# A change to a kernel

A Trainium2 kernel in raw Bass. Each change is traced through the code before it is run; then its result is given, and at the end why.

## The inputs

From the reference program:

~~~python
D_MODEL = 1024
BATCH = 1
SEQ = 1024
DEPTH = 2
DEC_BATCH = 8
DEC_SEQ = 8
PAST_LEN = 4096
PAGE_SIZE = 128
F32 = jnp.float32
EPS = 1e-6
N_EVEN = (DEPTH + 1) // 2
N_ODD = DEPTH // 2
GLA_HEADS = 4
GLA_DK = 64
GLA_DV = 128
GLA_RANK = 16
GLA_TAU = 16.0
GLA_CHUNK = 64
GLA_QK = GLA_HEADS * GLA_DK
GLA_VW = GLA_HEADS * GLA_DV
MLA_HEADS = 8
MLA_NOPE = 64
MLA_ROPE = 32
MLA_V = 64
MLA_QK = MLA_NOPE + MLA_ROPE
MLA_VW = MLA_HEADS * MLA_V
Q_LORA = 384
KV_LORA = 256
ROPE_THETA = 10000.0
Q_BLOCK = 128
EVEN_SPLITS = (GLA_QK, GLA_QK, GLA_VW, GLA_VW, GLA_RANK, Q_LORA, KV_LORA, MLA_ROPE, MLA_VW)
EVEN_IN = sum(EVEN_SPLITS)
EVEN_MIX = GLA_VW + MLA_VW
D_RNN = 1280
RNN_BLOCKS = 10
RNN_BW = D_RNN // RNN_BLOCKS
CONV_W = 4
LRU_C = 8.0
kernel_name = 'hybrid_gla_mla_rglru_step'
~~~

The reference program's inputs, by name, type and shape:

~~~text
x_prompt: float32 [1, 1024, 1024]
x_sample: float32 [8, 8, 1024]
state_gla: float32 [1, 8, 4, 64, 128]
cache_ckv: float32 [1, 320, 128, 256]
cache_kr: float32 [1, 320, 128, 32]
state_rglru_h: float32 [1, 8, 1280]
state_rglru_conv: float32 [1, 8, 3, 1280]
page_table: int32 [8, 32]
ln_even: float32 [1, 1024]
w_in_even: float32 [1, 1024, 2736]
gla_w_f2: float32 [1, 16, 256]
gla_b_f: float32 [1, 256]
gla_out_norm: float32 [1, 128]
mla_q_norm: float32 [1, 384]
mla_kv_norm: float32 [1, 256]
mla_w_uq: float32 [1, 384, 768]
mla_w_ukv: float32 [1, 256, 1024]
mla_qh_norm: float32 [1, 96]
mla_kh_norm: float32 [1, 96]
w_out_even: float32 [1, 1024, 1024]
ln_odd: float32 [1, 1024]
w_in_odd: float32 [1, 1024, 2560]
conv_w: float32 [1, 4, 1280]
conv_b: float32 [1, 1280]
rg_w_a: float32 [1, 10, 128, 128]
rg_b_a: float32 [1, 1280]
rg_w_x: float32 [1, 10, 128, 128]
rg_b_x: float32 [1, 1280]
rg_lambda: float32 [1, 1280]
w_out_odd: float32 [1, 1280, 1024]
~~~

## The kernel

This version passes the check below. Parts that the changes do not touch are left out, as marked.

~~~python
from contextlib import ExitStack
import itertools
import numpy as np
import concourse.bass as bass
from concourse import mybir
F32 = mybir.dt.float32
F32R = mybir.dt.float32r
I32 = mybir.dt.int32
ALU = mybir.AluOpType
ACT = mybir.ActivationFunctionType
X = mybir.AxisListType.X
EPS = 1e-6
# ... lines 13 to 19 left out
PT = SEQ // P
TILES = PT + 1
# ... lines 22 to 28 left out
QW = HG * DK
# ... lines 30 to 48 left out
def rows(t):
    return P if t < PT else NS
# ... lines 51 to 68 left out
        self.dve_steps = Steps(self.sem("dve_steps"))
# ... lines 70 to 137 left out
def split_high(act, high, whole):
    return act.activation(high, whole, ACT.Copy)
def split_low(dve, low, whole, high):
    return dve.tensor_tensor(low, whole, high.bitcast(F32), ALU.subtract)
def norm_project_even(c, d, src, constants_of, xh, xl, gla_in, qm, km, et):
# ... lines 143 to 151 left out
    with ExitStack() as ctx:
# ... lines 153 to 191 left out
        before = {u: n for n, (u, _, _) in enumerate(spilled)}
# ... lines 193 to 203 left out
        with nc.Block() as block:
# ... lines 205 to 388 left out
            def _(act):
# ... lines 390 to 397 left out
                def norm(t):
# ... lines 399 to 401 left out
                    act.activation(xn[t % 2][0:rows(t), :], xs[t % NX][0:rows(t), :], ACT.Copy,
# ... lines 403 to 416 left out
                def keep_v(t):
# ... lines 418 to 422 left out
                    act.activation(v[:, t, :], pz[t % 2][:, 0, :], ACT.Copy).then_inc(kept, 1)
# ... lines 424 to 460 left out
                for u, (b, i) in enumerate(units):
# ... lines 462 to 473 left out
                    elif b == Q:
# ... lines 475 to 477 left out
                        act.activation(dst[:, 0:2 * third].rearrange("p (a n) -> p a n", a=2), z[:, 0:2, 0:third],
                                       ACT.Copy, scale=scale)
                        act.activation(dst[:, 2 * third:], z[:, 2, 0:TOK - 2 * third], ACT.Copy, scale=scale)\
# ... lines 481 to 491 left out
                    else:
# ... lines 493 to 501 left out
                        if i < PT:
                            act.activation(dst, z[:, 0, 0:w], ACT.Silu if b == GA else ACT.Copy).then_inc(kept, 1)
# ... lines 504 to 510 left out
                        if (b, i) == (GA, 0):
                            act.wait_ge(fa_turned, TILES)
                            step(act, act.activation(fa[:, 0:SEQ], fat[0], ACT.Copy))
                            act.activation(fa[:, SEQ:], fat[1], ACT.Copy).then_inc(fa_kept, 1)
# ... lines 515 to 522 left out
def gla(c, d, big, ga, v, qk, qm, km, et, cqk, lat, wuq):
    first_sem = len(c.own)
    nc = c.nc
    with ExitStack() as ctx:
# ... lines 527 to 531 left out
        k_tok = c.sb(ctx, "k_tok", [P, 2, QW])
        S = c.sb(ctx, "S", [P, 4, 2, DV])
# ... lines 534 to 540 left out
        pa, pk = [z[:, 0:2, :] for z in pak], pak[0][:, 2:4, :].rearrange("p a n -> p (a n)")
# ... lines 542 to 544 left out
        a_kept, inter_made = c.sem("a_kept"), c.sem("gla_inter_made")
        k_made, k_kept = c.sem("k_made"), c.sem("k_kept")
        u_made, s_made = c.sem("u_made"), c.sem("s_made")
# ... lines 548 to 550 left out
        state_out = c.shared("gla_state_out")
        wq_in = c.shared("mla_wq_in")
        q_zeroed, ga_scaled = c.sem("q_zeroed"), c.sem("ga_scaled")
        tile_in = [c.sem(f"gla_tile_in{i}") for i in range(3)]
        o_summed, o_rooted = c.sem("o_summed"), c.sem("o_rooted")
        latents_squared = c.sem("latents_squared")
        NC = NCH + NB
        def out_of(t):
            return pos[:, t % 2, :, 0:2 * DV].rearrange("p a (i n) -> p a i n", i=2)
        def turned_of(t):
            return pos[:, t % 2, 0, :].rearrange("p (h n) -> p h n", h=HG)
        def heads_of(ap):
            return ap.rearrange("p (i a) n -> p a i n", a=2)
        with nc.Block() as block:
            @block.sync
            def _(sp):
                for dst, name in ((cm, "gla_causal"), (cms, "gla_causal_s"), (rm, "gla_rows")):
                    sp.dma_start(dst[:, :], d[name]).then_inc(masks_in, 16)
                for t in range(TILES):
                    r = rows(t)
                    sp.dma_start(ga[0:r, t, :], d["ga"][cols(t), :]).then_inc(tile_in[t // 3], 16)
                    sp.dma_start(cqk[0:r, t, :], d["cqk"][cols(t), :]).then_inc(tile_in[t // 3], 16)
                sp.dma_start(S0[:, :, :, :], d["state_gla"]).then_inc(gla_in, 16)
                for part in tile_in:
                    sp.wait_ge(part, 96)
                sp.dma_start(wuq[:, :, :], d["mla_w_uq"].rearrange("(k p) n -> p k n", p=P)).then_inc(wq_in, 16)
                sp.dma_start(d["kr_p"].rearrange("(t p) n -> p t n", p=P), cqk[:, 0:PT, QL + KVL:]).then_inc(state_out, 16)
                sp.dma_start(d["kr_s"], cqk[0:NS, PT, QL + KVL:]).then_inc(state_out, 16)
                sp.wait_ge(s_made, 2 * NC)
                sp.dma_start(d["gla_state"][:, 0], S[:, NCH % 4, :, :]).then_inc(state_out, 16)
                sp.dma_start(d["gla_state"][:, 1:], S0[:, :, :, :]).then_inc(state_out, 16)
            @block.tensor
            def _(pe):
                def scores(t):
                    if t >= 1:
                        pe.wait_ge(k_kept, t)
                    for h in range(HG):
                        w = HALVES[h % 2]
                        mm = pe.matmul(pa[h % 2][0:rows(t), h // 2, 0:rows(t)], km[w, h // 2, cols(t)],
                                       qm[w, h // 2, cols(t)], start=True, stop=True)
                    for i in range(2):
                        mm = pe.transpose(pk[0:rows(t), i * P:(i + 1) * P], qk[:, 2 + i, cols(t)],
                                          c.ident[:, :])
                    mm.then_inc(k_made, 1)
                def updates(t):
                    pe.wait_ge(k_kept, t + 1)
                    for par in range(2):
                        n = 2 * t + par
                        if n >= 2:
                            pe.wait_ge(s_made, 2 * (n - 1))
                        s = slice(par * CH, par * CH + CH)
                        for h in range(HG):
                            w = HALVES[h % 2]
                            mm = pe.matmul(pu[n % 2][w, h // 2, :], k_tok[s, t % 2, h * DK:(h + 1) * DK],
                                           v[s, t, h * DV:(h + 1) * DV], start=True, stop=True)
                        mm.then_inc(u_made, 1)
                def turn(t):
                    pe.wait_ge(o_done, t + 1)
                    for h in range(HG):
                        mm = pe.transpose(turned_of(t)[:, h, 0:rows(t)], o[0:rows(t), t % 2, h * DV:(h + 1) * DV],
                                          c.ident[0:rows(t), 0:rows(t)])
                    mm.then_inc(x_made, 1)
                scores(0)
                updates(0)
                for t in range(PT):
                    scores(t + 1)
                    po = out_of(t)
                    pe.wait_ge(a_kept, t + 1)
                    if t >= 2:
                        pe.wait_ge(x_kept, t - 1)
                    for h in range(HG):
                        pe.matmul(po[:, h % 2, h // 2, :], a_sb[:, t % 2, h, :], v[:, t, h * DV:(h + 1) * DV],
                                  start=(h < 2), stop=True, skip_group_check=True)
                    pe.wait_ge(s_made, 2 * (2 * t + 1))
                    for par in range(2):
                        n = 2 * t + par
                        if n:
                            for i in range(2):
                                for a, w in enumerate(HALVES):
                                    mm = pe.matmul(po[HALVES[par], a, i, :],
# ... lines 631 to 640 stand in the diff
                pe.wait_ge(x_kept, PT - 1)
                pe.wait_ge(gla_in, 16)
                for i in range(2):
                    for b in range(NB):
                        for a, w in enumerate(HALVES):
                            mm = pe.matmul(po[0:NS, a, i, :], qz[w, i, b, :], S0[w, b, i, :],
                                           start=(i == 0 and b == 0), stop=True, skip_group_check=True)
                mm.then_inc(inter_made, 1)
                pe.wait_ge(inter_made, 1)
                for h in range(HG):
                    mm = pe.matmul(po[0:NS, h % 2, h // 2, :], a_sb[0:NS, PT % 2, h, 0:NS], v[0:NS, PT, h * DV:(h + 1) * DV],
                                   start=False, stop=True, skip_group_check=True)
                mm.then_inc(o_made, 1)
                turn(PT - 1)
                pe.wait_ge(zk_made, 1)
                for b in range(NB):
                    n = NCH + b
                    pe.wait_ge(s_made, 2 * (n - 1))
                    for h in range(HG):
                        w = HALVES[h % 2]
                        mm = pe.matmul(pu[n % 2][w, h // 2, :], kz[:, b, h * DK:(h + 1) * DK],
                                       v[0:NS, PT, h * DV:(h + 1) * DV], start=True, stop=True)
                    mm.then_inc(u_made, 1)
                turn(PT)
            @block.gpsimd
            def _(pool):
                pool.memset(qz[:, :, :, :], 0.0).then_inc(q_zeroed, 1)
                def gates(t):
                    g4 = ga[0:rows(t), t, :].rearrange("p (h n) -> p h n", h=HG)
                    pool.wait_ge(tile_in[t // 3], 96)
                    pool.tensor_tensor(g4, g4, over(c.out_norm[0:rows(t), :], 1, HG), ALU.mult).then_inc(ga_scaled, 1)
                gates(0)
                gates(1)
                for t in range(TILES):
                    if t + 2 < TILES:
                        gates(t + 2)
                    r = r4[0:rows(t), t, :]
                    pool.wait_ge(o_summed, t + 1)
                    c.pool_steps(pool, pool.tensor_scalar(r, r, EPS, None, ALU.add))
                    c.inverse_root(pool, r).then_inc(o_rooted, 1)
                pool.wait_ge(latents_squared, 1)
                c.pool_steps(pool, pool.tensor_scalar(lat[:, 0:PT, 0:2], lat[:, 0:PT, 0:2], EPS, None, ALU.add))
                c.pool_steps(pool, pool.tensor_scalar(lat[0:NS, PT:, 0:2], lat[0:NS, PT:, 0:2], EPS, None, ALU.add))
                for m in (lat[:, 0:PT, 0:2], lat[0:NS, PT:, 0:2]):
                    c.pool_steps(pool, pool.tensor_tensor(m, m, over(c.mhalf[0:m.shape[0], :], 1, m.shape[1])
# ... lines 686 to 693 stand in the diff
                        c.act_steps(act, act.activation(csq[0:r, 0:b - a], cqk[0:r, t, a:b], ACT.Square,
                                                        scale=n ** -0.5, accum_out=lat[0:r, t, i:i + 1]))
                    if t == PT:
                        act.sem_inc(latents_squared, 1)
                    act.wait_ge(o_made, t + 1)
                    if t >= 1:
                        act.wait_ge(o_summed, t)
                    act.activation(sq[0:r, :].rearrange("p (a n) -> p a n", a=2),
                                   pos[0:r, t % 2, :, 0:2 * DV], ACT.Square,
                                   scale=DV ** -0.5).then_inc(o_squared, 1)
                    if t >= 1:
                        act.wait_ge(x_made, t)
                        act.activation(big[:, 0:4, cols(t - 1)], turned_of(t - 1), ACT.Copy).then_inc(x_kept, 1)
                act.wait_ge(x_made, TILES)
                act.activation(big[:, 0:4, cols(PT)], turned_of(PT)[:, :, 0:NS], ACT.Copy).then_inc(x_kept, 1)
            @block.vector
            def _(dve):
                step = c.dve_steps
                dve.wait_ge(masks_in, 48)
                def keep(t):
                    r = rows(t)
                    dve.wait_ge(k_made, t + 1)
                    if t >= 2:
                        dve.wait_ge(o_made, t - 1)
                    mask = cm if t < PT else cms
                    step(dve, dve.scalar_tensor_tensor(out=a_sb[0:r, t % 2, 0:HG:2, 0:r], in0=pa[0][0:r, :, 0:r],
                                                       scalar=3e38, in1=over(mask[0:r, :], 1, 2),
                                                       op0=ALU.min, op1=ALU.mult))
# ... lines 722 to 730 stand in the diff
                        dve.wait_ge(s_made, 2 * n)
                    if NCH > n >= 4:
                        dve.wait_ge(o_made, (n - 4 + 1) // 2 + 1)
                    for i in range(2):
                        if n == 0:
                            dve.tensor_copy(S[:, 1, i, :], pu[0][:, i, :]).then_inc(s_made, 1)
                            continue
                        old = S[:, n % 4, i, :] if n < NCH else S0[:, n - NCH, i, :]
                        new = S[:, (n + 1) % 4, i, :] if n < NCH else old
                        dve.scalar_tensor_tensor(out=new, in0=old, scalar=et[:, i, n:n + 1],
                                                 in1=pu[n % 2][:, i, :], op0=ALU.mult, op1=ALU.add)\
                           .then_inc(s_made, 1)
                def sums(t):
                    r = rows(t)
                    dve.wait_ge(o_squared, t + 1)
                    dve.tensor_reduce(r4[0:r, t, :], sq[0:r, :].rearrange("p (h n) -> p h n", h=HG), X, ALU.add)\
                       .then_inc(o_summed, 1)
                def finish(t):
                    r = rows(t)
                    dve.wait_ge(o_rooted, t + 1)
                    dve.wait_ge(ga_scaled, t + 1)
                    if t >= 2:
                        dve.wait_ge(x_made, t - 1)
                    ov = heads_of(o[0:r, t % 2, :].rearrange("p (h n) -> p h n", h=HG))
                    step(dve, dve.tensor_tensor(ov, out_of(t)[0:r],
                                                over(r4[0:r, t, :].rearrange("p (a i) -> p a i", a=2), 3, DV), ALU.mult))
                    dve.tensor_tensor(o[0:r, t % 2, :], o[0:r, t % 2, :], ga[0:r, t, :], ALU.mult).then_inc(o_done, 1)
                keep(0)
                state(0)
                state(1)
                for t in range(PT):
                    keep(t + 1)
                    if t >= 1:
                        finish(t - 1)
                    sums(t)
                    if t == 0:
                        dve.wait_ge(q_zeroed, 1)
                        for b in range(NB):
                            last = dve.tensor_copy(qz[:, :, b, b * NT:(b + 1) * NT],
                                                   qk[:, 0:2, SEQ + b * NT:SEQ + (b + 1) * NT])
                        last.then_inc(z_made, 1)
                    if t + 1 < PT:
                        state(2 * t + 2)
                        state(2 * t + 3)
                dve.wait_ge(gla_in, 16)
                dve.wait_ge(k_kept, TILES)
                for b in range(NB):
                    last = dve.tensor_scalar(kz[:, b, :], k_tok[0:NS, PT % 2, :], rm[:, b:b + 1], None, ALU.mult)
                last.then_inc(zk_made, 1)
                finish(PT - 1)
                sums(PT)
                dve.wait_ge(o_made, TILES)
                for b in range(NB):
                    state(NCH + b)
                finish(PT)
    c.retire(first_sem)
def rotate(dve, step, out, x, a, b, rot, each=False):
    n, h = x.shape[1], ROPE // 2
    def r(lo, hi):
        return rot[:, :, lo:hi] if each else over(rot[:, lo:hi], 1, n)
    step(dve, dve.tensor_tensor(a, x, r(0, ROPE), ALU.mult))
    step(dve, dve.tensor_tensor(b[:, :, 0:h], x[:, :, h:], r(ROPE, ROPE + h), ALU.mult))
    step(dve, dve.tensor_tensor(b[:, :, h:], x[:, :, 0:h], r(ROPE + h, 2 * ROPE), ALU.mult))
    return dve.tensor_tensor(out, a, b, ALU.add)
def mla_heads(c, d, cqk, lat, QT, QS, KT, VB, wuq):
    first_sem = len(c.own)
    nc = c.nc
    with ExitStack() as ctx:
        wukv = c.sb(ctx, "wukv", [P, 2, HM * (NOPE + VD)])
        cT = c.sb(ctx, "cT", [P, 2, 5, P])
        q = c.sb(ctx, "q", [P, 2, HM, QKD])
        k = c.sb(ctx, "k", [P, 2, HM, QKD])
        sqq = c.sb(ctx, "sqq", [P, HM, QKD])
        sqk = c.sb(ctx, "sqk", [P, HM, NOPE])
        rqk = c.sb(ctx, "rqk", [P, 2, 2, HM])
        krr = c.sb(ctx, "krr", [P, TILES, ROPE])
        ta = c.sb(ctx, "ta", [P, HM, ROPE])
        tb = c.sb(ctx, "tb", [P, HM, ROPE])
        pt = c.ps(ctx, "mla_pt", [P, HM, P])
        pq = c.ps(ctx, "mla_pq", [P, 2, 512])
# ... lines 811 to 824 left out
        with nc.Block() as block:
# ... lines 826 to 893 left out
            def _(act):
                act.wait_ge(state_out, 64)
                def latents(t):
# ... lines 897 to 899 left out
                    act.activation(cT[:, t % 2, :, 0:rows(t)], pt[:, 0:5, 0:rows(t)], ACT.Copy).then_inc(ct_kept, 1)
                def heads(t):
                    act.wait_ge(q_turned, t + 1)
                    act.activation(QT[:, :, cols(t)] if t < PT else QS[:, :, :], ph[0:QKD, :, 0:rows(t)], ACT.Copy)\
                       .then_inc(QT_kept, 1)
                    if t < PT:
                        act.wait_ge(k_turned, t + 1)
                        act.activation(KT[:, :, cols(t)], pt[0:QKD, :, 0:rows(t)], ACT.Copy).then_inc(KT_kept, 1)
                latents(0)
                for t in range(TILES):
# ... lines 910 to 917 left out
                    act.activation(four(q[0:r, t % 2]), pq4, ACT.Copy)
# ... lines 919 to 921 left out
                    if t < PT:
                        act.activation(VB[0:r, t, :].rearrange("p (a h w) -> p a h w", a=2, w=VD),
                                       kv4(r)[:, :, :, NOPE:], ACT.Copy)
                    act.activation(four(sqk[0:r, :, :]), kv4(r)[:, :, :, 0:NOPE], ACT.Square, scale=QKD ** -0.5)
                    act.activation(four(k[0:r, t % 2, :, 0:NOPE]), kv4(r)[:, :, :, 0:NOPE], ACT.Copy).then_inc(kv_kept, 1)
# ... lines 927 to 977 left out
def prompt_attention(c, d, big, QT, KT, VB, gbT, wk):
# ... lines 979 to 1005 left out
    with ExitStack() as ctx:
# ... lines 1007 to 1034 left out
        with nc.Block() as block:
# ... lines 1036 to 1103 left out
            def _(act):
                for n, (i, h) in enumerate(units):
# ... lines 1106 to 1116 left out
                    for at in parts[n]:
                        if at % 2 == 0:
                            _, lo, hi = order[at]
                            act.wait_ge(turned, at + 1)
                            act.activation(prT[:, n % 4, lo:hi, :], pt[at % 2][:, 0:hi - lo, :], ACT.Copy).then_inc(kept_act, 1)
# ... lines 1122 to 1181 left out
def page_queries(c, d, QS, wk, new, WQ, qhl, QR, M, ACC, table, rotp, cp, kr, pages_in):
    first_sem = len(c.own)
    nc = c.nc
    with ExitStack() as ctx:
# ... lines 1186 to 1197 left out
        with nc.Block() as block:
# ... lines 1199 to 1236 left out
            def _(act):
                act.dma_start(new.mask.rearrange("p a n -> p (a n)"), d["new_mask"]).then_inc(mask_in, 16)
                act.activation(new.cks, c.cks[:, :], ACT.Copy)
                act.activation(new.rks[:, :], c.rks[:, :], ACT.Copy)
                for half in range(2):
                    act.wait_ge(keys_turned, half + 1)
                    act.activation(wkT[:, half * 8:half * 8 + 8, :], p4[0:NOPE, half * 8:half * 8 + 8, :], ACT.Copy)\
                       .then_inc(keys_kept, 1)
                act.wait_ge(latents_turned, 1)
                act.activation(new.ckT, pc[:, 0:2, :], ACT.Copy)
                act.activation(new.krT, pc[0:ROPE, 2, :], ACT.Copy)
                act.wait_ge(zeroed, 1)
                act.wait_ge(queries_turned, 1)
                for g in range(GP):
                    w = slice(g * ROPE, (g + 1) * ROPE)
                    act.activation(QR[w, :, g, :].rearrange("p b (h q) -> p b h q", h=HM),
                                   pr[w, :].rearrange("p (h b q) -> p b h q", h=HM, b=NB), ACT.Copy)
                act.wait_ge(parts_made, 1)
                act.activation(WQ[:, 1].rearrange("p k s a n -> p (k s a) n")[:, :, 0:HM // 2 * NOPE],
                               WQ[:, 0].rearrange("p k s a n -> p (k s a) n")[:, :, 0:HM // 2 * NOPE], ACT.Copy)
# ... lines 1257 to 1282 left out
def paged(c, d, WQ, qhl, QR, M, ACC, table, rotp, cp, kr, pages_in, w_first, of_batch, new):
# ... lines 1284 to 1305 left out
    with ExitStack() as ctx:
# ... lines 1307 to 1323 left out
        pk = [c.ps(ctx, f"pg_k{i}", [P, 2, 512]) for i in range(2)]
# ... lines 1325 to 1339 left out
        def spread_in(b):
            return po[:, P:P + HQ] if b < NB - 1 else pk[0][:, 0, 0:HQ]
        def ended(p):
            return [(b, p - NPG * (b + 1)) for b in range(NB) if 0 <= p - NPG * (b + 1) < LAST]
        with nc.Block() as block:
# ... lines 1345 to 1390 left out
            def _(pe):
# ... lines 1392 to 1411 left out
                def expand(p):
# ... lines 1413 to 1418 left out
                    for a in range(2):
                        for m, (w, s) in enumerate(((ch, 0), (ch, 1), (cl, 0))):
                            for k in range(2):
                                mm = pe.matmul(pk[p % 2][:, a, 0:WIDE + HQ // 2], w[:, p % CS, k, :], WQ[:, b % 2, k, s, a, :],
# ... lines 1423 to 1498 left out
            def _(act):
                def keep_keys(g):
                    act.wait_ge(kr_turned, g + 1)
                    if g >= 2:
                        act.wait_ge(roped, g - 1)
                    act.activation(krT[:, g % 2, :], turned_keys, ACT.Copy).then_inc(krT_kept, 1)
                def high(p):
# ... lines 1506 to 1508 left out
                    act.activation(ch[:, p % CS, :, :], pc[p % 2][:, :, :], ACT.Copy).then_inc(high_kept, 1)
                def squares(p):
# ... lines 1511 to 1514 left out
                    act.activation(sq[:, p % 2, :, :].rearrange("p (a h) w -> p a (h w)", a=2), pk[p % 2][:, :, 0:WIDE],
# ... lines 1516 to 1520 left out
                    act.activation(s1[:, b % 2, l, :].rearrange("p (a n) -> p a n", a=2), pk[p % 2][:, :, WIDE:WIDE + HQ // 2],
                                   ACT.Copy).then_inc(scores_kept, 1)
                def after(b, l):
# ... lines 1524 to 1530 left out
                    if l == AT["keep"]:
# ... lines 1532 to 1534 left out
                        act.activation(av[:, :], po[:, 0:KVL + 1], ACT.Copy).then_inc(values_kept, 1)
                high(0)
                high(1)
                for p in range(NPAGES + LAST):
                    if p + 2 < NPAGES:
                        if p == 2:
                            keep_keys(0)
                        if p % GP == 2:
                            keep_keys(p // GP + 1)
# ... lines 1544 to 1703 left out
def finish_even(c, d, big, wk, ACC, w, w_first, residual, result, gain, first):
# ... lines 1705 to 1708 left out
    with ExitStack() as ctx:
# ... lines 1710 to 1724 left out
        py = [c.ps(ctx, f"out0_py{i}", [P, 2, 512]) for i in range(2)]
# ... lines 1726 to 1738 left out
        with nc.Block() as block:
# ... lines 1740 to 1833 left out
            def _(act):
# ... lines 1835 to 1846 left out
                for t in range(TILES):
# ... lines 1848 to 1857 left out
                    act.activation(xn[0:r, :], y[0:r, t % 2, :], ACT.Copy, scale=ri[0:r, t:t + 1]).then_inc(normed, 1)
# ... lines 1859 to 1914 left out
def rglru_and_out(c, d, xh, xl, x, yT, first, w8, w, residual, result):
    nc = c.nc
    HIST = CW - 1
    with ExitStack() as ctx:
# ... lines 1919 to 1946 left out
        u_made, g_made, gate_made, gates = c.sem("u_made_o"), c.sem("g_made"), c.sem("gate_made"), c.sem("gates")
# ... lines 1948 to 1977 left out
        with nc.Block() as block:
# ... lines 1979 to 2054 left out
            def _(pe):
                with pe.Fori(0, RB // 2) as i:
                    for s in range(2):
                        n = 2 * i + s
                        for z, kept, made in ((0, u_kept, u_made), (1, g_kept, g_made)):
# ... lines 2060 to 2116 left out
            def _(act):
# ... lines 2118 to 2127 left out
                def block_of(i, s, then=False):
                    n = 2 * i + s
                    act.wait_ge(u_made, n + 1)
                    act.wait_ge(y_made, n + 2)
                    act.activation(us[:, :, HIST:], pz[0][:, 2, last:last + NS].rearrange("p (b q) -> p b q", b=NB), ACT.Copy)\
                       .then_inc(prep, 1)
                    act.activation(two_thirds(up[:, HIST:]), pz[0][:, 0:2, 0:third], ACT.Copy)
                    act.activation(up[:, HIST + 2 * third:], pz[0][:, 2, 0:last], ACT.Copy).then_inc(u_kept, 1)
# ... lines 2136 to 2307 left out
        both = outer.enter_context(ExitStack())
# ... lines 2309 to 2459 left out
~~~

## The check

Each version is built for the chip and then run in the instruction-level simulator with its race detector on. The run must end, and the outputs must be finite and agree with the reference within bounds. A version can fail by a data race, a semaphore race, a deadlock, NaN or inf, wrong values, a read of memory that it has not written, or a refusal by the build. The simulator fills memory that was never written with NaN and refuses most reads of bytes that still belong to an earlier tile.

## Change 1, to the kernel above

~~~diff
--- before.py
+++ after.py
@@ -631,10 +631,10 @@
                                                    qk[w, i, t * P + par * CH:t * P + par * CH + CH],
                                                    S[w, n % 4, i, :], start=False, stop=True, skip_group_check=True)
                     mm.then_inc(o_made, 1)
+                    if t + 1 < PT:
+                        updates(t + 1)
                     if t >= 1:
                         turn(t - 1)
-                    if t + 1 < PT:
-                        updates(t + 1)
                 pe.wait_ge(a_kept, PT + 1)
                 pe.wait_ge(z_made, 1)
                 po = out_of(PT)
@@ -686,8 +686,16 @@
                                                           .broadcast_to(list(m.shape)), ALU.pow))
             @block.scalar
             def _(act):
+                def keep_keys(t):
+                    act.wait_ge(k_made, t + 1)
+                    if t >= 2:
+                        act.wait_ge(u_made, 2 * (t - 1))
+                    act.activation(k_tok[0:rows(t), t % 2, :], pk[0:rows(t), :], ACT.Copy).then_inc(k_kept, 1)
+                keep_keys(0)
                 for t in range(TILES):
                     r = rows(t)
+                    if t + 1 < TILES:
+                        keep_keys(t + 1)
                     act.wait_ge(tile_in[t // 3], 96)
                     for i, (a, b) in enumerate(((0, QL), (QL, QL + KVL), (QL + KVL, QL + KVROW))):
                         n = (QL, KVL, QKD)[i]
@@ -722,9 +730,6 @@
                     dve.scalar_tensor_tensor(out=a_sb[0:r, t % 2, 1:HG:2, 0:r], in0=pa[1][0:r, :, 0:r], scalar=3e38,
                                              in1=over(mask[0:r, :], 1, 2), op0=ALU.min, op1=ALU.mult)\
                        .then_inc(a_kept, 1)
-                    if t >= 2:
-                        dve.wait_ge(u_made, 2 * (t - 1))
-                    dve.tensor_copy(k_tok[0:r, t % 2, :], pk[0:r, :]).then_inc(k_kept, 1)
                 def state(n):
                     dve.wait_ge(u_made, n + 1)
                     if n:
~~~

### Trace

1. The hunks, in diff order.
- PE loop: `updates(t + 1)` moves ahead of `turn(t - 1)`. Touches pu, k_tok, u_made, k_kept, s_made, o_done and x_made.
- ScalarE: new `keep_keys(t)` reads PSUM pk, writes `k_tok[0:r, t % 2, :]`, waits k_made and u_made, and increments k_kept. It is called once before the loop and then one tile ahead.
- VectorE `keep(t)`: loses its u_made wait, the copy pk → k_tok, and the k_kept increment. It keeps the reads of pa[0] and pa[1] and the a_kept increment.

2. PE reorder, for t = 0, 1 and 7. At t=0, `updates(1)` waits `k_kept` ≥ 2, then s_made ≥ 2 and ≥ 4. The s_made counts come from state(0) and state(1), which need u_made 1 and 2 from `updates(0)`. k_kept 2 is `keep_keys(1)`, run by ScalarE at the top of its t=0 trip after k_made 2, which `scores(1)` has already issued. At t=1, `updates(2)` wants k_kept 3 (ScalarE trip 1, after `scores(2)`) and s_made up to 8, from state(3). State(3) ends VectorE trip 0, whose `sums(0)` needs o_squared 1, hence o_made 1, already given in PE trip 0. `turn(0)` then follows. At t=7 no update is issued and `turn(6)` runs. Is there a cycle? ScalarE's `x_made` ≥ t comes after its own `keep_keys(t + 1)`, and `turn(t - 1)` needs only keys already kept. No cycle appears.

3. The wait on k_tok reuse. `keep_keys(2)` writes slot 0 after `act.wait_ge(u_made, 2 * (t - 1))` = 2, so both products of `updates(0)` have read the slot. `keep_keys(8)` waits u_made 14, which covers `updates(6)`, the last reader of slot 0. The final kz reader has `dve.wait_ge(k_kept, TILES)` ahead of it. The moved copy of the keys is ordered at its destination. ScalarE may read PSUM and write SBUF, and both operands are [r, 256], so the operand is legal.

4. The source of that copy. `pa, pk = [z[:, 0:2, :] for z in pak], pak[0][:, 2:4, :]...`: pk and pa[0] are parts of one tensor. pk is copied whole into a k_tok row of QW = 4·64 = 256, so its inner width is 128. Two slots of pa[0] plus two of pk give 512 fp32 words, which is 2048 bytes. The declaration is left out, but 512 fp32 words laid together are one bank if it is fp32 and bank-aligned.
Can the two engines read it together? `keep(0)` on VectorE starts after `dve.wait_ge(k_made, t + 1)` and reads `pa[0][0:r, :, 0:r]`. `keep_keys(0)` on ScalarE starts after `act.wait_ge(k_made, t + 1)`. Both are released by the same increment on the same partitions, and no wait stands between them. The Trainium skill's PSUM page says that VectorE and ScalarE accesses to one bank and quadrant at once collide, read against read and disjoint columns included. Before the change both reads sat on VectorE's queue. The suspicion stays open as a failure.

5. The other duty of k_kept. `scores(t)` begins `pe.wait_ge(k_kept, t)` and then overwrites pa[0], pa[1] and pk. In the old code the k_kept increment came from the VectorE copy issued after both pa reads, so that wait stood behind them. Now k_kept 1 comes from ScalarE alone.
Is there another wait that orders `scores(1)` after `keep(0)`'s reads of pa? PE issues `scores(0)`, `updates(0)` (k_kept ≥ 1), then `scores(1)` (k_kept ≥ 1). `pe.wait_ge(a_kept, t + 1)` comes only after `scores(t + 1)` in the same trip. At t=0 PE has waited on nothing from VectorE by then. ScalarE's `keep_keys(0)` waits only k_made. So the matmuls of `scores(1)` into pa[0] and pa[1] are unordered with the `scalar_tensor_tensor` reads of tile 0. This holds whatever the bank layout is: the same bytes are read and written.
In a middle trip, t=4, `scores(5)` needs k_kept 5, while the last a_kept seen is 4; `keep(4)`'s reads are again uncovered. The last, `scores(8)`, behaves the same with a_kept 7.

6. Remaining places. `a_sb` reuse in `keep(t)` still waits `o_made` ≥ t − 1, and a_kept still follows both mask products, so a_sb itself is ordered. k_kept has one incrementing engine and monotonic waits, so no semaphore race is seen. No unwritten read is introduced: k_tok's first PE read follows k_kept 1.

7. Ranking. Step 5 is a missing order on every schedule, met at tile 0: a PE write over pa against VectorE's read of it. Step 4 is a second unordered pair in the same bank, also at tile 0. Wrong values could follow from either, but the race detector meets the unordered access first. The forecast is a data race around pak in the first trip.

Verdict before the run: it fails with a data race (chance of passing: 3 in 100).

### Result

The version failed with a data race.

~~~text
PsumBankConflict: PSUM bank conflict (core 0): DVE READ(pa0) and the earlier PE WRITE(pa0) both use PSUM bank 0, partitions 0-31, and nothing orders them: the earlier instruction is PE instruction #1515 and engine DVE is only synchronized with PE instructions through #1501.
Prior Instruction I-2657 :  PE Matmult out=[dt.float32@pa0_set+384:[[512, 128], [1, 128]]] in=[dt.float32@ident_set:[[128, 128], [1, 128]], dt.float32@qk_set+3392:[[4352, 128], [1, 128]]] start_tensor_calc=True stop_tensor_calc=True is_transpose=True tile_size=(128, 128) tile_position=(0, 0)  update:S[k_made]++1
Current Instruction I-3230 : DVE TensorScalarPtr wait:S[k_made]>=1 out=[dt.float32@a_sb_set:[[1024, 128], [256, 2], [1, 128]]] in=[dt.float32@pa0_set:[[512, 128], [1, 256]], 300000000000000000000000000000000000000, dt.float32@gla_causal_set:[[128, 128], [0, 2], [1, 128]]] op0=AluOpType.min reverse0=False op1=AluOpType.mult reverse1=False apply_transpose=False is_tensor_scalar_addr=False is_scalar_tensor_tensor=True is_tensor_tensor_scan=False negate_second_output=False  update:S[dve_steps]++1
~~~

## Trying a fix

Step 5 found it: `qk_set+3392` with `k_made` marks the last transpose of `scores(1)`, PE #1515, against the `k_made>=1` read in `keep(0)`, ordered only through #1501. Making `keep_keys` wait for `a_kept` restores what `k_kept` promised and also separates step 4's readers.

~~~diff
--- before.py
+++ after.py
@@ -689,4 +689,5 @@
                 def keep_keys(t):
                     act.wait_ge(k_made, t + 1)
+                    act.wait_ge(a_kept, t + 1)
                     if t >= 2:
                         act.wait_ge(u_made, 2 * (t - 1))
~~~

Both mask products now precede the key copy, so `k_kept` covers every reader before `scores(t + 1)` writes, and the two reading engines take turns on the bank. `keep(t + 1)` needs only earlier `k_kept` and `o_made` counts, so the extra wait closes no cycle, the last tile included. The remaining risk is a bank shared through the left-out declarations, or a hidden fault of the reordered `updates`; both look unlikely. Chance of passing: 91 in 100.

The patched version passed the check.

The pass confirms the order that the added wait gives; the reordered `updates` was not tested alone, and the patched version was not run on a chip. The patch cures the fault. A tile's key copy can no longer overlap its mask products, and ScalarE's later work in the same trip now stands behind them too.

"needs only earlier `k_kept` and `o_made` counts" is false: `keep(t + 1)` also waits `k_made` ≥ t + 2 and stands behind `finish`, `sums` and `state` calls. No cycle follows. No other place needs mending.

## Why change 1 failed

Before the change, VectorE's `tensor_copy` made the `k_kept` increment from behind both reads of pa, so `pe.wait_ge(k_kept, t)` covered them.

A chip could be harmed. The Trainium skill's PSUM page says that a TensorE write and a VectorE read on one bank and quadrant at once raise `PSUM_COLLISION` and return wrong data; even without overlap, `keep(0)` could read tile 1's scores.

The trace in hindsight. The forecast before the first run was right, and step 5 decided it at tile 0.

Step 5 errs in "`keep(4)`'s reads are again uncovered". Before `scores(5)`, PE runs `turn(2)` in trip 3 and waits `o_done` ≥ 3; that comes from `finish(2)`, which VectorE queues after `keep(4)`. "The last, `scores(8)`, behaves the same" is false likewise: `turn(5)` waits `o_done` ≥ 6, from `finish(5)`, queued after `keep(7)`. Only `scores(1)` and `scores(2)` lack cover.

The result settles step 4's layout doubt: rows of 512 fp32, bank 0. Its ScalarE and VectorE read pair is not the one reported; the patched version orders it with the `a_kept` wait.

To carry over. When a PSUM copy moves to another engine and takes its semaphore increment along, list what that increment also proved by queue order, such as earlier reads of the same bank. Check those reads against the next PE write and against the moved copy itself.
